# A change to a kernel

A Trainium2 kernel in Tile. Each change is traced through the code before it is run; then its result is given, and at the end why.

## The inputs

From the reference program:

~~~python
D_MODEL = 1024
BATCH = 1
SEQ = 128
DEPTH = 1
DEC_BATCH = 1
DEC_SEQ = 512
PAST_LEN = 128
GRID_W = 64
NA_HEADS = 8
HEAD_DIM = 64
NA_WIDTH = NA_HEADS * HEAD_DIM
WIN_R = 8
WIN_C = 16
ROPE_BASE = 10000.0
DN_HEADS = 8
DN_DK = 64
DN_DV = 64
DN_QK_WIDTH = DN_HEADS * DN_DK
DN_V_WIDTH = DN_HEADS * DN_DV
DN_CONV_CH = 2 * DN_QK_WIDTH + DN_V_WIDTH
CONV_W = 5
CHUNK = 64
D_FF = 4 * D_MODEL
N_MOD = 6
EPS = 1e-6
NEG_INF = -1e30
IN_SIZES = (NA_WIDTH, NA_WIDTH, NA_WIDTH, DN_CONV_CH, 2 * DN_HEADS, 2 * DN_HEADS, DN_V_WIDTH, D_MODEL, D_MODEL)
IN_COLS = 3 * NA_WIDTH + DN_CONV_CH + 4 * DN_HEADS + DN_V_WIDTH + 2 * D_MODEL
kernel_name = 'neighbourhood_deltanet_flow_step'
_drawn_inputs = setup_inputs
def setup_inputs(seed: int = 0) -> dict:
    key = jax.random.key(seed)
    ks = jax.random.split(key, 24)
    f32 = jnp.float32
    def nrm(k, shape, s):
        return jax.random.normal(k, shape, f32) * s
    dt = jnp.exp(jax.random.uniform(ks[16], (DEPTH, 2, DN_HEADS), f32, math.log(1e-3), math.log(1e-1)))
    return {
        'x_prompt': nrm(ks[0], (BATCH, SEQ, D_MODEL), 1.0),
        'x_sample': nrm(ks[1], (DEC_BATCH, DEC_SEQ, D_MODEL), 1.0),
        'c': nrm(ks[2], (DEC_BATCH, D_MODEL), 1.0),
        'cache_na_k': nrm(ks[3], (DEC_BATCH, DEPTH, NA_HEADS, PAST_LEN, HEAD_DIM), 1.0),
        'cache_na_v': nrm(ks[4], (DEC_BATCH, DEPTH, NA_HEADS, PAST_LEN, HEAD_DIM), 1.0),
        'state_delta': nrm(ks[5], (DEC_BATCH, DEPTH, 2, DN_HEADS, DN_DK, DN_DV), DN_DK ** -0.5),
        'c_ctx': nrm(ks[6], (D_MODEL,), 1.0),
        'w_ada': nrm(ks[7], (DEPTH, D_MODEL, N_MOD * D_MODEL), 0.5 * D_MODEL ** -0.5),
        'b_ada': nrm(ks[8], (DEPTH, N_MOD * D_MODEL), 0.02),
        'norm_pre1': 1.0 + nrm(ks[9], (DEPTH, D_MODEL), 0.05),
        'norm_post1': 1.0 + nrm(ks[10], (DEPTH, D_MODEL), 0.05),
        'norm_pre2': 1.0 + nrm(ks[11], (DEPTH, D_MODEL), 0.05),
        'norm_post2': 1.0 + nrm(ks[12], (DEPTH, D_MODEL), 0.05),
        'w_in': nrm(ks[13], (DEPTH, D_MODEL, IN_COLS), D_MODEL ** -0.5),
        'conv_w': nrm(ks[14], (DEPTH, CONV_W, DN_CONV_CH), CONV_W ** -0.5),
        'a_log': jnp.log(jax.random.uniform(ks[15], (DEPTH, 2, DN_HEADS), f32, 1.0, 16.0)),
        'dt_bias': dt + jnp.log(-jnp.expm1(-dt)),
        'dn_norm': 1.0 + nrm(ks[17], (DEPTH, DN_DV), 0.05),
        'na_rpb': nrm(ks[18], (DEPTH, NA_HEADS, 2 * WIN_R - 1, 2 * WIN_C - 1), 0.02),
        'w_ao': nrm(ks[19], (DEPTH, NA_WIDTH, D_MODEL), NA_WIDTH ** -0.5),
        'w_do': nrm(ks[20], (DEPTH, DN_V_WIDTH, D_MODEL), DN_V_WIDTH ** -0.5),
        'w_out': nrm(ks[21], (DEPTH, D_MODEL, D_MODEL), D_MODEL ** -0.5),
        'w_ff1': nrm(ks[22], (DEPTH, D_MODEL, D_FF), D_MODEL ** -0.5),
        'w_ff2': nrm(ks[23], (DEPTH, D_FF, D_MODEL), D_FF ** -0.5),
    }
def setup_inputs(seed=0):
    import zlib
    import numpy as np
    out = dict(_drawn_inputs(seed))
    spreads = {}
    factors = {'norm_post1': 3.523,
     'norm_pre2': 3.638,
     'norm_post2': 4.072,
     'dn_norm': 3.936,
     'na_rpb': 200.0,
     'cache_na_k': 2.699}
    for name, (base, spread) in spreads.items():
        noise = np.random.default_rng([zlib.crc32(name.encode()), seed]).standard_normal(out[name].shape)
        drawn = base * np.exp(spread * noise) if base else spread * noise
        out[name] = __import__('jax').numpy.asarray(drawn.astype(out[name].dtype))
    for name, factor in factors.items():
        out[name] = (out[name] * factor).astype(out[name].dtype)
    return out
~~~

## The kernel

This version passes the check below. Parts that the changes do not touch are left out, as marked.

~~~python
from contextlib import ExitStack
import numpy as np
import concourse.bass as bass
import concourse.tile as tile
from concourse import mybir
from concourse._compat import with_exitstack
F32 = mybir.dt.float32
F32R = mybir.dt.float32r
BF16 = mybir.dt.bfloat16
I32 = mybir.dt.int32
AF = mybir.ActivationFunctionType
ALU = mybir.AluOpType
AX = mybir.AxisListType
PSUM = bass.MemoryType.PSUM
P = 128
# ... lines 16 to 18 left out
HP = 4
EPS = 1e-6
NEG = -1e30
TILES = [(0, 128), (128, 128), (256, 128), (384, 128), (512, 128)]
HALVES = [(0, 320), (320, 320)]
FILL = ("qv", "vqmqmqmqmqmqmqmgmgagagagagagagaggagggggg")
PAIRS = [(0, 0), (1, 4), (2, 3), (3, 2), (4, 1)]
_CW = {}
def _const_arrays():
    p = np.arange(128)
    loc = p % 64
    same = (p[:, None] // 64) == (p[None, :] // 64)
    f64 = np.arange(64)
# ... lines 32 to 40 stand in the diff
            ("blk2", ((p[:, None] % 32) // 16) == np.arange(2)[None, :]),
            ("s16", (p[:, None] % 16) < np.arange(16)[None, :]),
            ("i16", (p[:, None] % 16) == np.arange(16)[None, :]),
            ("sel", (p[:, None] % 32) == np.arange(2)[None, :]),
        ],
        [
            ("m_gt", same & (p[:, None] > p[None, :])),
            ("m_ge", same & (p[:, None] >= p[None, :])),
            ("m_lt", same & (p[:, None] < p[None, :])),
            ("m_le", same & (p[:, None] <= p[None, :])),
# ... lines 51 to 56 stand in the diff
    for i, parts in enumerate(packs):
        off = 0
        out = []
        for n, a in parts:
            a = np.asarray(a, np.float32)
            _CW[n] = (i, off, a.shape[1])
            off += a.shape[1]
            out.append(a)
        res.append(np.ascontiguousarray(np.concatenate(out, 1)))
    return res
_CONST = _const_arrays()
def _rope_tables():
    nf = 16
    inv = np.float32(10000.0) ** (-np.arange(nf, dtype=np.float32) / np.float32(nf))
    pos = np.arange(512)
    cos = np.zeros((64, 512), np.float32)
    sin = np.zeros((64, 512), np.float32)
    for half, pp in ((0, pos // 64), (1, pos % 64)):
# ... lines 75 to 80 left out
    return np.concatenate([np.tile(cos, (2, 1)), np.tile(sin, (2, 1))], 1).astype(np.float32)
@with_exitstack
def body(ctx: ExitStack, tc: tile.TileContext, I, O, dbg=None):
    nc = tc.nc
    dbg = dbg or {}
    V, S, G, PE = nc.vector, nc.scalar, nc.gpsimd, nc.tensor
    def dump(name, ap):
        if name in dbg:
            nc.sync.dma_start(dbg[name], ap)
    cpool = ctx.enter_context(tc.tile_pool(name="cpool", bufs=1))
    wpool = ctx.enter_context(tc.tile_pool(name="wpool", bufs=4))
    pp = ctx.enter_context(tc.tile_pool(name="pp", bufs=2, space=PSUM))
    def ps_mm():
        return pp.tile([P, 512], F32, tag="mm", name="ps_mm", bufs=2)
    def ps_tp():
        return pp.tile([P, 512], F32, tag="tp", name="ps_tp", bufs=2)
    def ps_tb():
        return pp.tile([P, 512], F32, tag="tb", name="ps_tb", bufs=1)
    tcnt = [0]
    def ps_t3():
        tcnt[0] += 1
        return ps_tp() if tcnt[0] % 3 else ps_tb()
    def ps_st(i):
        return pp.tile([P, 512], F32, tag=f"st{i}", name=f"ps_st{i}", bufs=1)
    cst = [cpool.tile([P, _CONST[0].shape[1]], F32, tag="cst", name="cst"), None]
    nc.scalar.dma_start(cst[0], I["consts0"])
    def C(n):
        i, o, w = _CW[n]
        return cst[i][:, o : o + w]
# ... lines 110 to 114 left out
        V.tensor_scalar(i, x.bitcast(I32), 1, None, op0=ALU.logical_shift_right)
# ... lines 116 to 128 left out
        raw = pool[0].tile([P, 1024], F32, tag=tag, name="raw", bufs=pool[1])
# ... lines 130 to 132 left out
    def split(raw, kt, n, pool=None, eng=V):
        pool = pool or wpool
        hi = pool.tile([P, 1024], F32R, tag="whi", name="whi")
        lo = pool.tile([P, 1024], F32R, tag="wlo", name="wlo")
        S.copy(hi, raw)
        eng.tensor_tensor(lo, raw, hi.bitcast(F32), op=ALU.subtract)
# ... lines 139 to 160 left out
    with tc.tile_pool(name="small0", bufs=1) as sp0:
# ... lines 162 to 166 left out
        S.activation(th0, c2, AF.Tanh, scale=0.5)
        V.memset(csl, 0.0)
        V.scalar_tensor_tensor(th0, th0, 1.0, c2, op0=ALU.add, op1=ALU.mult)
        V.tensor_scalar(csl[:, :, 0:2], th0.rearrange("p (k r) -> p k r", r=2), 0.5, None, op0=ALU.mult)
    def ada_rows(c, pool):
        raws = [load_raw(I["w_ada"][c, :, i * 1024 : i * 1024 + 1024], tag=t).rearrange("p (k n) -> p k n", k=4)
                for i, t in enumerate(("whi", "wlo") if pool is gp else ("raw", "raw"))]
        ps = ps_mm()
# ... lines 175 to 179 left out
        S.copy(rows, ps[:, :256])
        return rows
    def ada_cols(rows, kk, dst, bcol, nsel, pool):
        pc = ps_mm()
        for i in range(2):
            PE.matmul(pc[:, 2 * i : 2 * i + 2], rows[:, i * 128 : i * 128 + 128], C("sel"), start=True, stop=True)
        V.tensor_scalar(dst[:, 0, kk], pc[:, 0:2], b_ada[:, bcol + kk : bcol + kk + 1], None, op0=ALU.add)
        t = pool.tile([P, 2], F32, tag="adat", name="adat", bufs=2)
        V.tensor_scalar(t, pc[:, 2:4], b_ada[:, bcol + 8 + kk : bcol + 9 + kk], 1.0, op0=ALU.add, op1=ALU.add)
        V.tensor_scalar(dst[:, 1, kk], t, npre[:, nsel * 8 + kk : nsel * 8 + kk + 1], None, op0=ALU.mult)
    def ada_gate(rows, which, j, pool):
        pc = ps_mm()
        PE.matmul(pc[:2, :256], C("sel"), rows, start=True, stop=True)
        gb, gn = [pool.tile([2, 256], F32, tag="gth", name="gbn", bufs=3) for i in range(2)]
        for i, x in enumerate((gb, gn)):
            nc.sync.dma_start(x, I["gate_c"][which, j, i])
        V.tensor_tensor(gb, gb, pc[:2, :256], op=ALU.add)
        V.tensor_tensor(gb, gb, gn, op=ALU.mult)
        nc.sync.dma_start(g_d[which, :, j * 256 : j * 256 + 256], gb)
    def gate_bcast(which, pool):
        gB = pool.tile([P, 2, D], F32, tag="gB", name="gB", bufs=1)
        for r in range(2):
            nc.scalar.dma_start(gB[:, r], g_d[which, r : r + 1, :].to_broadcast([P, D]))
        return gB
    hctx = ExitStack()
    hpool = hctx.enter_context(tc.tile_pool(name="hpool", bufs=1))
    hhi = hpool.tile([P, KT, T], F32R, tag="hhi", name="hhi")
    hlo = hpool.tile([P, KT, T], F32R, tag="hlo", name="hlo")
    gctx = ExitStack()
    gp = gctx.enter_context(tc.tile_pool(name="gp", bufs=3, side="right", reuse_waits="tile"))
    rctx = ExitStack()
    tk = rctx.enter_context(tc.tile_pool(name="tk", bufs=1))
    ba = tk.tile([P, 5, 32], F32, tag="ba", name="ba")
    kqS = tk.tile([P, 2, HP, 644], F32, tag="kqS", name="kqS")
# ... lines 214 to 233 stand in the diff
    with tc.tile_pool(name="xp", bufs=1, side="right") as xp:
        xh = [kqS.rearrange("p i a c -> p (i a c)")[:, i * 2560 : i * 2560 + 2560].rearrange("p (t c) -> p t c", t=5)
              for i in range(2)]
        xTs = [y.rearrange("p t c -> p (t c)").rearrange("p (k c) -> p k c", k=4) for y in (vt, kt)]
        xT = [y[:, k] for y in xTs for k in range(4)]
        rawp[:] = [xp, 6]
        with tc.manual_schedule(engines={mybir.EngineType.SP}):
            for t in range(5):
                for i in range(2):
                    nc.sync.dma_start(xh[i][:, t], I["x"][t, :, i * 512 : i * 512 + 512])
            ss = xp.tile([P, 5, 2], F32, tag="ss", name="ss")
            for a, b in ((0, 2), (2, 4), (4, 5)):
# ... lines 246 to 253 left out
                for t in range(a, b):
                    for i in range(2):
# ... lines 256 to 259 left out
                        (S.copy if i == 0 else V.tensor_copy)(xTs[i][:, :, t * 128 : t * 128 + 128], ps.rearrange("p (k c) -> p k c", k=4))
            zps = [ps_st(0), ps_st(1), ps_st(2), ps_tp(), ps_tp()]
            zw = [None] * 4
            AHEAD = 2
            for kk in range(KT + AHEAD):
                if kk in (1, 5):
                    for i in range(2):
                        zw[kk // 4 * 2 + i] = load_raw(I["w_z"][kk // 4 * 2 + i], pool=(cv, 4))
# ... lines 268 to 272 left out
                if k % 2 == 0:
                    zh, zl = split(zw[k // 2], 2, 512, eng=G)
                hf = xp.tile([P, T], F32, tag="sq", name="hf", bufs=3)
                for r, sl in ((0, slice(0, 128)), (1, slice(128, 640))):
                    S.activation(hhi[:, k, sl], xT[k][:, sl], AF.Identity,
                                 scale=mod1[:, 1, k, r : r + 1], bias=mod1[:, 0, k, r : r + 1])
                    V.tensor_scalar(hf[:, sl], xT[k][:, sl], mod1[:, 1, k, r : r + 1], mod1[:, 0, k, r : r + 1],
                                    op0=ALU.mult, op1=ALU.add)
                V.tensor_tensor(hlo[:, k], hf, hhi[:, k].bitcast(F32), op=ALU.subtract)
                for t in range(5):
                    a, w = TILES[t]
                    ah, al, bh, bl = hhi[:, k, a : a + w], hlo[:, k, a : a + w], zh[:, k % 2], zl[:, k % 2]
# ... lines 285 to 291 stand in the diff
    dump("hhi", hhi.bitcast(F32))
    dump("hlo", hlo.bitcast(F32))
    def tok_pairs(t, w):
        a, n = TILES[t]
        return [(hhi[:, k, a : a + n], hlo[:, k, a : a + n], *w[k]) for k in range(KT)]
    def feat_pairs(whi, wlo, half):
        a, w = HALVES[half]
        return [(whi[:, k], wlo[:, k], hhi[:, k, a : a + w], hlo[:, k, a : a + w]) for k in range(KT)]
    TS = [0] + [132 + 128 * t for t in range(4)]
    rawp[:] = [cv, 4]
    behind.append(lastd[0])
    for t in range(5):
        ps = zps[t]
        zz = cv.tile([P, 512], F32, tag="zz", name="zz", bufs=2)
        zt = cv.tile([P, 512], F32, tag="zt", name="zt", bufs=2)
        S.activation(zt, ps, AF.Tanh, scale=0.5)
        V.scalar_tensor_tensor(zz, zt, 1.0, ps, op0=ALU.add, op1=ALU.mult)
        G.tensor_tensor(zz, zz, dnw, op=ALU.mult)
        nc.scalar.dma_start(z_d[:, t], zz)
    wba = cv.tile([P, KT, 32], F32, tag="wba", name="wba")
    with tc.issue_after(lastd[0]):
        nc.sync.dma_start(wba, I["w_ba"])
    baT = cv.tile([P, T], F32, tag="baT", name="baT")
    for half in range(2):
        a, w = HALVES[half]
        ps = ps_mm()
        for k2 in range(2):
            for i, y in enumerate((hhi, hlo)):
# ... lines 320 to 323 left out
        S.copy(baT[:, a : a + w], ps[:, :w])
    ps = ps_mm()
    for t in range(5):
        a, w = TILES[t]
        PE.matmul(ps[:, 32 * t : 32 * t + 32], baT[:, a : a + w], C("sel32"), start=True, stop=True)
    S.copy(ba.rearrange("p t c -> p (t c)"), ps[:, :160])
    S.activation(ab[:, 32:48], ab[:, 0:16], AF.Exp)
    t1 = cv.tile([P, 5, 16], F32, tag="t1", name="t1")
    t2 = cv.tile([P, 5, 16], F32, tag="t2", name="t2")
    t3 = cv.tile([P, 5, 16], F32, tag="t3", name="t3")
    V.tensor_scalar(t1, ba[:, :, 0:16], -1.0, 80.0, op0=ALU.mult, op1=ALU.min)
    S.activation(t1, t1, AF.Exp)
    V.tensor_scalar(t1, t1, 1.0, None, op0=ALU.add)
    V.reciprocal(beta, t1)
    V.tensor_tensor(t1, ba[:, :, 16:32], ab[:, 16:32].unsqueeze(1).to_broadcast([P, 5, 16]), op=ALU.add)
    V.scalar_tensor_tensor(t2, t1, -1.0, t1, op0=ALU.mult, op1=ALU.max)
    S.activation(t2, t2, AF.Exp, scale=-1.0)
    V.tensor_scalar(t3, t2, 2.0, None, op0=ALU.add)
    V.reciprocal(t3, t3)
    V.tensor_tensor(t2, t2, t3, op=ALU.mult)
    V.tensor_tensor(t3, t2, t2, op=ALU.mult)
    po = cv.tile([P, 5, 16], F32, tag="po", name="po")
    V.tensor_scalar(po, t3, 2.0 / 17, 2.0 / 15, op0=ALU.mult, op1=ALU.add)
    for n in (13, 11, 9, 7, 5, 3, 1):
        V.tensor_tensor(po, po, t3, op=ALU.mult)
        V.tensor_scalar(po, po, 2.0 / n, None, op0=ALU.add)
    V.tensor_tensor(po, po, t2, op=ALU.mult)
# ... lines 351 to 365 stand in the diff
                  start=True, stop=True)
    S.activation(E4.rearrange("p a t h -> p (a t h)"), pe4[:, :160], AF.Exp)
    pg = ps_tp()
    for par in range(2):
        PE.matmul(pg[:, par * 80 : par * 80 + 80], C(f"h{par}"), gg.rearrange("p t h -> p (t h)"), start=True, stop=True)
    pgv = pg[:, :160].rearrange("p (r t d h) -> p r t d h", r=2, t=5, d=2)
    for hq in range(2):
        hs = slice(64 * hq, 64 * hq + 64)
        for par in range(2):
# ... lines 375 to 386 stand in the diff
        V.memset(b[:, 130:134], 0.0)
        V.memset(b[:, 646:648], 0.0)
    ss = cb.tile([P, 5, 8], F32, tag="ss", name="ss")
    vT = cb.tile([P, HP, 644], F32, tag="vT", name="vT")
    o, _ = _CW["h0"][1:]
    halves2 = cst[1][:, o + 127 : o + 129]
    for x in range(3):
        sT = (kqS[:, 1], kqS[:, 0], vT)[x]
        pss = ps_tb() if x == 0 else None
        for hp in range(HP):
            mt = 4 * x + hp
            whi, wlo = load_w(I["w_dn"][mt], KT, 128, eng=G)
# ... lines 399 to 402 left out
            S.copy(b[:, 2:130], ps0[:, 0:128])
            S.copy(b[:, 134:326], ps0[:, 128:320])
            S.copy(b[:, 326:646], ps1[:, :320])
            y = cb.tile([P, 644], F32, tag="y", name="y", bufs=2)
# ... lines 407 to 410 left out
            ty = cb.tile([P, 644], F32, tag="ty", name="ty", bufs=1)
            S.activation(ty, y, AF.Tanh, scale=0.5)
            V.scalar_tensor_tensor(sT[:, hp], ty, 1.0, y, op0=ALU.add, op1=ALU.mult)
            if x == 0:
                s2 = cb.tile([P, 644], F32, tag="s2", name="s2", bufs=2)
                S.activation(s2, sT[:, hp], AF.Square)
                for t in range(5):
                    PE.matmul(pss[:, 8 * t + 2 * hp : 8 * t + 2 * hp + 2], s2[:, TS[t] : TS[t] + 128], halves2, start=True, stop=True)
        for t in range(5) if x else ():
            ps = ps_t3()
# ... lines 421 to 427 stand in the diff
                S.activation(s2, ps, AF.Square)
                V.tensor_reduce(ss[:, t], s2.rearrange("p (h d) -> p h d", h=8), axis=AX.X, op=ALU.add)
        if x < 2:
            s4 = cb.tile([P, 40], F32, tag="s4", name="s4")
            V.tensor_scalar(s4, ss.rearrange("p t h -> p (t h)") if x else pss[:, :40], 4 * EPS, None, op0=ALU.add)
# ... lines 433 to 447 stand in the diff
            for par in range(2):
                sl = slice(64 * par, 64 * par + 64)
# ... lines 450 to 459 stand in the diff
    dctx = ExitStack()
    dpx = ExitStack()
    dp = dpx.enter_context(tc.tile_pool(name="dp", bufs=1, side="right", reuse_waits="tile"))
    dn = dctx.enter_context(tc.tile_pool(name="dn", bufs=1, reuse_waits="tile"))
# ... lines 464 to 480 stand in the diff
        return dp.tile([P, 512], F32, tag="tmp", name=name, bufs=2)
    def transpose4(src, out, ps=None):
        ps = ps_tp() if ps is None else ps
# ... lines 484 to 498 stand in the diff
    HS = [slice(0, 64), slice(64, 128)]
    def grams(m):
        res = [ps_tp().rearrange("p (i a d) -> p i a d", i=2, a=4) for hq in range(2)]
        for hp in range(HP):
            for par in range(2):
                a = TS[m] + 64 * par
                for hq, hs in enumerate(HS):
                    PE.matmul(res[hq][HS[par], :, hp], kqS[hs, 0, hp, a : a + 64], kqS[hs, :, hp, a : a + 64], start=True, stop=True)
        return res
    QD = [slice(32 * i, 32 * i + 32) for i in range(4)]
    seen = set()
    gr_d = tc.dram_tile([4, P, 1024], F32, name="gr_d")
    def prep(mf, mb, buf):
# ... lines 512 to 527 stand in the diff
                    nc.scalar.dma_start(gst.rearrange("p q i a d -> p (q i a d)"), gr_d[m - 1])
                    gr = [gst[:, hq] for hq in range(2)]
                else:
                    gr = grams(m)
                    if mf != mb:
                        for hq in range(2):
                            S.copy(gst[:, hq], gr[hq])
                        nc.scalar.dma_start(gr_d[m - 1], gst.rearrange("p q i a d -> p (q i a d)"))
            for hq in range(2):
                V.tensor_tensor(hq_view(U[:, d])[:, hq], gr[hq][:, 0], hq_view(DB)[:, hq], op=ALU.mult)
            kq = dn.tile([P, 512], F32, tag="KQD", name=f"KQD{d}", bufs=4)
            for hq in range(2):
                V.tensor_tensor(hq_view(kq)[:, hq], gr[hq][:, 1], hq_view(Dm)[:, hq], op=ALU.mult)
            KQD.append(kq)
            if d == 0:
                yield
        U5 = U.rearrange("p d (h b c) -> p b (d h) c", h=8, b=4)
        Ud = dp.tile([P, 16, 16], F32, tag="Ud", name="Ud")
        V.tensor_scalar(Ud, U5[:, 0], C("blk")[:, 0:1], None, op0=ALU.mult)
        for b in range(1, 4):
            V.scalar_tensor_tensor(Ud, U5[:, b], C("blk")[:, b : b + 1], Ud, op0=ALU.mult, op1=ALU.add)
        V.tensor_tensor(Ud, Ud, C("s16").unsqueeze(1).to_broadcast([P, 16, 16]), op=ALU.mult)
        Y = dp.tile([P, 16, 16], F32, tag="Yd", name="Yd")
        V.tensor_copy(Y, C("i16").unsqueeze(2).to_broadcast([P, 16, 16]))
        for q in range(15, 0, -1):
            w = 16 - q
            tq = dp.tile([P, 16, 16], F32, tag="tq", name="tq")
            V.stream_shuffle(tq[:, q:, :].rearrange("p c u -> p (c u)"), Y[:, q:, :].rearrange("p c u -> p (c u)"),
                             [q] * 16 + [16 + q] * 16)
            V.tensor_tensor(tq[:, q:, :], tq[:, q:, :], Ud[:, :, q].unsqueeze(1).to_broadcast([P, w, 16]), op=ALU.mult)
            V.tensor_tensor(Y[:, q:, :], Y[:, q:, :], tq[:, q:, :], op=ALU.subtract)
        Yp = dp.tile([P, 16, 32], F32, tag="Yp", name="Yp", bufs=2)
        Yx = Y.rearrange("p c u -> p u c")
        for b in range(2):
            V.tensor_scalar(Yp[:, :, 16 * b : 16 * b + 16], Yx, C("blk2")[:, b : b + 1], None, op0=ALU.mult)
        Zp = dp.tile([P, 16, 32], F32, tag="Zp", name="Zp")
        flat = lambda t: t.rearrange("p u c -> p (u c)")
        V.transpose(flat(Zp), flat(Yp))
        yield
        pg_ = ps_tb()
# ... lines 568 to 573 left out
        Gm = dp.tile([P, 16, 32], F32, tag="Gm", name="Gm")
        S.copy(flat(Gm), pg_)
        yield
        pc_ = ps_tb()
# ... lines 578 to 581 left out
        V.tensor_tensor(Yp[:, :, 16:32], Yp[:, :, 16:32], pc_.rearrange("p (u c) -> p u c", u=16)[:, :, 16:32], op=ALU.subtract)
        Zp = dp.tile([P, 16, 32], F32, tag="Zq", name="Zq")
        V.transpose(flat(Zp), flat(Yp))
        yield
        pg2 = ps_tb()
        for u in range(16):
            d, h = u // 8, u % 8
            for par in range(2):
                r1, r2 = QD[2 * par], QD[2 * par + 1]
                PE.matmul(pg2[r2, u * 32 : u * 32 + 32], U[r1, d, h * 64 + 32 : h * 64 + 64], Zp[r1, u], start=True, stop=True,
                          tile_position=(64 * par, 64 * par + 32))
        Gm = dp.tile([P, 16, 32], F32, tag="Gm", name="Gm")
        for par in range(2):
            r2 = QD[2 * par + 1]
            S.copy(flat(Gm)[r2], pg2[r2])
        yield
        pc2 = ps_tb()
        for h in range(8):
            for par in range(2):
                r1, r2 = QD[2 * par], QD[2 * par + 1]
                PE.matmul(pc2[r1, h * 32 : h * 32 + 32], Gm[r2, h], Yp[r2, h], start=True, stop=True,
                          tile_position=(64 * par + 32, 64 * par))
                PE.matmul(pc2[r2, h * 32 : h * 32 + 32], Yp[r2, 8 + h], Gm[r2, 8 + h], start=True, stop=True,
                          tile_position=(64 * par + 32, 64 * par + 32))
        YZ = [YZb[d][buf] for d in range(2)]
        for qd in range(4):
            c0 = 32 * (qd % 2)
            V.tensor_copy(h8(YZ[0])[QD[qd], :, c0 : c0 + 32], Yp[QD[qd], 0:8])
            S.copy(h8(YZ[1])[QD[qd], :, c0 : c0 + 32], Zp[QD[qd], 8:16])
        for par in range(2):
            r1, r2 = QD[2 * par], QD[2 * par + 1]
            S.activation(h8(YZ[0])[r1, :, 32:64], pc2[r1, :256].rearrange("p (h c) -> p h c", h=8), AF.Copy, scale=-1.0)
            S.activation(h8(YZ[1])[r2, :, 0:32], pc2[r2, :256].rearrange("p (h c) -> p h c", h=8), AF.Copy, scale=-1.0)
        prs.append(dict(YZ=YZ, KQD=KQD, m=(mf, mb)))
    def halves(si, m):
        a = si % 2
        return [(slice(64 * a, 64 * a + 64), m[0]), (slice(64 - 64 * a, 128 - 64 * a), m[1])]
# ... lines 619 to 632 stand in the diff
            ps = [ps_st(2 * hq).rearrange("p (i a d) -> p i a d", i=2, a=4) for hq in range(2)]
            for i in range(2):
                for hp in range(HP):
                    for d in range(2):
                        a = TS[m[d]] + ts[d].start
                        for hq, hs in enumerate(HS):
                            PE.matmul(ps[hq][ts[d], i, hp], kqS[hs, i, hp, a : a + 64], St[hs, d, hp], start=True, stop=True)
            kS = dn.tile([P, 512], F32, tag="kS", name="kS", bufs=1)
            for hq in range(2):
                V.tensor_tensor(hq_view(kS)[:, hq], ps[hq][:, 0], bhq(fx[2], hq), op=ALU.mult)
            V.tensor_tensor(r, r, kS, op=ALU.subtract)
            yield
        pv = ps_st(1)
        for h in range(8):
            hc = slice(h * 64, h * 64 + 64)
            for d in range(2):
                PE.matmul(pv[ts[d], hc], pr["YZ"][d][ts[d], hc], r[ts[d], hc], start=True, stop=True)
        if not last:
            vd = dn.tile([P, 512], F32, tag="vd", name="vd", bufs=1)
            V.tensor_tensor(h8(vd), h8(pv), bch(fx[1]), op=ALU.mult)
        vn = dn.tile([P, 512], F32, tag="vn", name="vn", bufs=1)
# ... lines 654 to 666 stand in the diff
                nc.scalar.dma_start(ot[sl], o_d[mm, sl])
            if St is not None:
                G.tensor_tensor(ot, ot, qS, op=ALU.add)
        yield
        if not last:
            pS = [ps_st(2 * d)[:, :256].rearrange("p (a d) -> p a d", a=4) for d in range(2)]
            for hp in range(HP):
                for hq, hs in enumerate(HS):
                    hc = slice(128 * hp + 64 * hq, 128 * hp + 64 * hq + 64)
                    for d in range(2):
                        PE.matmul(pS[d][hs, hp], kt[ts[d], m[d], hc], vd[ts[d], hc], start=True, stop=True)
            for d in range(2):
                if St is not None:
                    V.tensor_tensor(Sn[:, d], Sn[:, d], pS[d], op=ALU.add)
                else:
                    S.copy(Sn[:, d], pS[d])
            st[0] = Sn
        o1 = ps_st(1)
        for h in range(8):
            hc = slice(h * 64, h * 64 + 64)
            for d in range(2):
                PE.matmul(o1[ts[d], hc], pr["KQD"][d][ts[d], hc], vn[ts[d], hc], start=True, stop=True)
        if not first:
            V.tensor_tensor(ot, ot, o1, op=ALU.add)
        elif St is not None:
            V.tensor_tensor(ot, qS, o1, op=ALU.add)
        else:
            S.copy(ot, o1)
        if first:
# ... lines 696 to 702 stand in the diff
        s8 = dn.tile([P, 8], F32, tag="fs8", name="fs8", bufs=2)
        V.tensor_reduce(s8, h8(fz), axis=AX.X, op=ALU.add)
        V.tensor_tensor(s8, s8, rq2, op=ALU.mult)
        V.tensor_scalar(s8, s8, EPS, None, op0=ALU.add)
        rs = newton_rsqrt(dn, s8, 8, "fo")
        V.tensor_tensor(rs, rs, rq, op=ALU.mult)
        zt = dn.tile([P, 512], F32, tag="fzt", name="fzt")
        for sl, mm in hv:
            nc.scalar.dma_start(zt[sl], z_d[sl, mm])
        G.tensor_tensor(h8(zt), h8(zt), bch(rs), op=ALU.mult)
        V.tensor_tensor(ot, ot, zt, op=ALU.mult)
        yield
        yield
        yield
        oT = dn.tile([P, HP, 128], F32, tag="fzt", name="oT")
        transpose4(ot, oT)
        for sl, mm in hv:
            a = TILES[mm][0]
            nc.scalar.dma_start(od_d[:, :, a + sl.start : a + sl.stop].rearrange("a p t -> p a t"), oT[:, :, sl])
    def fill_v(c):
        w = load_tok(I["w_v"][c], 256)
        cs = slice(c * 256, c * 256 + 256)
        for t in range(5):
# ... lines 726 to 728 left out
            S.copy(vv[:, :256], ps[:, :256])
# ... lines 730 to 732 left out
            yield
    def fill_qk(i):
        hp, mi = i // 2, i % 2
        whi, wlo = load_w(I["w_qk"][i], KT, 128)
        for half in range(2):
# ... lines 738 to 740 left out
            S.activation(vv, ps[:, :320], AF.Copy, scale=(-0.125 if mi == 0 else 1.0))
            nc.sync.dma_start(qk_d[hp, mi, :, half * 320 : half * 320 + 320], vv)
            if mi == 1 and half == 0:
                nc.sync.dma_start(O["kc"][hp], vv[:, 0:128])
            yield
    def fill_gate(j):
        whi, wlo = load_w(I["w_gate"][j], KT, 128)
        for half in range(2):
# ... lines 749 to 751 left out
            S.activation(th, ps[:, :320], AF.Tanh, scale=0.5)
            nc.sync.dma_start(gt_d[j, :, half * 320 : half * 320 + 320], th)
            yield
    def fill_mod(i):
        rows = ada_rows(8 + i, gp)
        yield lambda: ada_cols(rows, i, mod2, 24, 1, gp)
    def fill_ada(i):
        rows = ada_rows(16 + i, gp)
        yield lambda: ada_gate(rows, i // 4, i % 4, gp)
    def dense(kinds):
# ... lines 762 to 764 left out
        for ch in kinds:
            i = cnt[ch]
            cnt[ch] += 1
            for new in fns[ch](i):
# ... lines 769 to 771 left out
                yield
# ... lines 773 to 775 left out
    prs, fin = [], []
    def ahead(offset, *gens):
        with tc.high_priority(offset=offset):
            for g in gens:
                next(g, None)
    for _ in dense(FILL[0]):
        pass
    with tc.manual_schedule(engines={mybir.EngineType.PE}):
        units = dense(FILL[1])
        fins = []
        def slot(*parts):
            for off, g in parts:
                ahead(off, g)
            fins.extend(fin)
            fin.clear()
            for f in fins:
                ahead(3000, f)
# ... lines 793 to 809 stand in the diff
                for i in range(0 if st[0] is not None else 1, 3):
                    slot((5000, s_))
# ... lines 812 to 819 stand in the diff
                    for hq, hs in enumerate(HS):
                        nc.scalar.dma_start(so[hq, :, d], st[0][hs, d])
                st[0] = dn.tile([P, 2, HP, 64], F32, tag="S", name="S0", bufs=2)
                for d in range(2):
                    for hq, hs in enumerate(HS):
                        nc.scalar.dma_start(st[0][hs, d], si_[hq, :, d])
            if n < 3:
# ... lines 827 to 833 stand in the diff
            slot()
    for _ in units:
        pass
    dump("od", od_d)
    behind.clear()
    dctx.close()
    rctx.close()
    lctx = ExitStack()
    mctx = ExitStack()
    mb = mctx.enter_context(tc.tile_pool(name="mb", bufs=1, reuse_waits="tile"))
    brh = [None, mb.tile([P, HP, T], F32R, tag="aoh", name="aoh")][::-1]
    brl = [None, mb.tile([P, HP, T], F32R, tag="aol", name="aol")][::-1]
    dop = mb.tile([P, KT, T], F32, tag="dop", name="dop")
    mg = mctx.enter_context(tc.tile_pool(name="mg", bufs=1, reuse_waits="tile"))
    mcx = ExitStack()
    mc = mcx.enter_context(tc.tile_pool(name="mc", bufs=1, reuse_waits="tile"))
    with (
        tc.tile_pool(name="at0", bufs=2, side="right", reuse_waits="tile") as at0,
        tc.tile_pool(name="at", bufs=2, side="right", reuse_waits="tile") as at,
    ):
        def load_vw(hp):
            vw = at.tile([P, 4, 2, 256], F32, tag="vw", name="vw", bufs=1)
            for b in range(4):
                for kt in range(2):
                    nc.scalar.dma_start(vw[:, b, kt], v_rc[4 * kt : 4 * kt + 4, W0[b] : W0[b] + 32, hp * 128 : hp * 128 + 256])
# ... lines 859 to 863 left out
        nc.scalar.dma_start(rope, I["rope"])
        ckT = at0.tile([P, HP, 128], F32, tag="ckT", name="ckT", bufs=1)
        nc.scalar.dma_start(ckT, I["ckT"])
        cvt = at0.tile([P, 512], F32, tag="cvt", name="cvt", bufs=1)
        nc.scalar.dma_start(cvt, I["cv"])
# ... lines 869 to 875 left out
        for hp in range(HP):
            if hp == 2:
# ... lines 878 to 965 left out
    if True:
        brh[1] = mc.tile([P, HP, T], F32R, tag="doh", name="doh")
        brl[1] = mc.tile([P, HP, T], F32R, tag="dol", name="dol")
        for hp in range(HP):
# ... lines 970 to 973 left out
        for i in (1, 0):
            if i == 0:
                mcx.close()
                gctx.close()
                fr = lctx.enter_context(tc.tile_pool(name="fr", bufs=5, side="right", reuse_waits="tile"))
                rawp[:] = [fr, 5]
                mp = lctx.enter_context(tc.tile_pool(name="mp", bufs=1, side="right", reuse_waits="tile"))
                mhi = mp.tile([P, 5, KT, 128], F32R, tag="mhi", name="mhi")
                mlo = mp.tile([P, 5, KT, 128], F32R, tag="mlo", name="mlo")
                woA = octx.enter_context(tc.tile_pool(name="woA", bufs=3, side="right", reuse_waits="tile"))
            for c in range(4):
# ... lines 985 to 987 left out
                for mi in range(2):
# ... lines 989 to 991 left out
                    for t0, t1 in TG:
                        sl = slice(t0 * 128, t1 * 128)
# ... lines 994 to 1007 left out
    h2p = lctx.enter_context(tc.tile_pool(name="h2p", bufs=1, reuse_waits="tile"))
    h2f = h2p.tile([P, 5, KT, 128], F32, tag="h2f", name="h2f")
    with (
        octx,
        tc.tile_pool(name="woB", bufs=5, side="right", reuse_waits="tile") as woB,
        tc.tile_pool(name="my", bufs=2, reuse_waits="tile") as my,
    ):
        gB1 = gate_bcast(0, my)
        load_wo(5, woB)
        for t in range(5):
# ... lines 1018 to 1033 left out
            for i in range(2):
                sl = slice(i * 512, i * 512 + 512)
# ... lines 1036 to 1056 left out
    fa = lctx.enter_context(tc.tile_pool(name="ffa", bufs=1, reuse_waits="tile"))
# ... lines 1058 to 1074 left out
    def ff1_first():
        c = f_tiles()
        w = {q: load_w(I["w_ff1"][0, i], 4, 256) for q, i in (((0, 0), 0), ((1, 0), 3), ((0, 1), 1), ((1, 1), 2))}
        for t0, t1 in TG:
            for fb in range(4):
# ... lines 1080 to 1085 left out
                rl = sm("rl")
# ... lines 1087 to 1098 left out
        def prod(raw, B, ps, first=True):
# ... lines 1100 to 1132 left out
        G.tensor_tensor(S2, A12, S2, op=ALU.add)
# ... lines 1134 to 1154 left out
        def op(name, x, neg=False):
# ... lines 1156 to 1188 left out
        def prod(name, w, ps, dst, first=True, new=False):
# ... lines 1190 to 1211 left out
        G.tensor_tensor(T2, B21, T2, op=ALU.add)
# ... lines 1213 to 1219 left out
    tpl = tctx.enter_context(tc.tile_pool(name="tpl", bufs=1, side="right", reuse_waits="tile"))
# ... lines 1221 to 1250 left out
    with tc.tile_pool(name="fin", bufs=2, side="right", reuse_waits="tile") as fin_:
        gB2 = gate_bcast(1, fin_)
        w = {(kh, nh): split(w2_raw(7, kh, nh), 2, 512) for nh in range(2) for kh in range(2)}
        for blk in (None, (0, 0), (1, 0), (0, 1), (1, 1)):
# ... lines 1255 to 1283 left out
            for i in range(2):
                sl = slice(i * 512, i * 512 + 512)
# ... lines 1286 to 1348 left out
def kernel(**inputs):
# ... lines 1350 to 1353 left out
    arrays, I, O = {}, {}, {}
    for n, v in a.items():
        arrays[f"in_{n}_dram"] = v
        I[n] = nc.dram_tensor(f"in_{n}_dram", v.shape, mybir.dt.from_np(v.dtype), kind="ExternalInput").ap()
    for n, s in _OUT.items():
        O[n] = nc.dram_tensor(f"out_{n}_dram", s, F32, kind="ExternalOutput").ap()
# ... lines 1360 to 1373 left out
~~~

## The check

Each version is built for the chip and then run in the instruction-level simulator with its race detector on. The run must end, and the outputs must be finite and agree with the reference within bounds. A version can fail by a data race, a semaphore race, a deadlock, NaN or inf, wrong values, a read of memory that it has not written, or a refusal by the build. The simulator fills memory that was never written with NaN and refuses most reads of bytes that still belong to an earlier tile. Tile gives a tile its slot at its first write; tiles of one tag take their slots in the order in which the code first writes them, while other ready work may be reordered; a deadlock over slots is found when the kernel is built.

## Change 1, to the kernel above

~~~diff
--- before.py
+++ after.py
@@ -32,9 +32,6 @@
     packs = [
         [
             ("ident", np.eye(128)),
-            ("mv_le", loc[:, None] <= f64[None, :]),
-            ("mv_lt", loc[:, None] < f64[None, :]),
-            ("mv_ge", loc[:, None] >= f64[None, :]),
             ("neg_up", NEG * (loc[:, None] > f64[None, :])),
             ("neg_lo", NEG * (loc[:, None] < f64[None, :])),
             ("blk", (loc[:, None] // 16) == np.arange(4)[None, :]),
@@ -51,6 +48,8 @@
             ("sel32", (p[:, None] % 32) == np.arange(32)[None, :]),
             ("h0", np.repeat(p[:, None] < 64, 128, 1)),
             ("h1", np.repeat(p[:, None] >= 64, 128, 1)),
+            ("rl", np.concatenate([(p[:, None] < 48) & (p[None, :] // 64 == p[:, None] % 16 // 8),
+                                   (p[:, None] >= 48) & (p[:, None] % 8 == np.arange(512)[None, :] // 64)], 1)),
         ],
     ]
     res = []
@@ -214,20 +213,21 @@
     kt = tk.tile([P, 5, 512], F32, tag="kt", name="kt")
     vt = tk.tile([P, 5, 512], F32, tag="vt", name="vt")
     beta = tk.tile([P, 5, 16], F32, tag="beta", name="beta")
-    ghi = tk.tile([P, 5, 16], F32R, tag="ghi", name="ghi")
-    glo = tk.tile([P, 5, 16], F32R, tag="glo", name="glo")
     E4 = tk.tile([P, 4, 5, 8], F32, tag="E4", name="E4")
     bp = tk.tile([P, 5, 16], F32, tag="bp", name="bp")
     EgS = tk.tile([P, 10, 2, 4], F32, tag="EgS", name="EgS")
-    SX = tk.tile([P, 10, 6, 8], F32, tag="SX", name="SX")
+    SX = tk.tile([P, 10, 5, 8], F32, tag="SX", name="SX")
     rq2 = tk.tile([P, 10, 8], F32, tag="rq2", name="rq2")
     z_d = tc.dram_tile([P, 5, 512], F32, name="z_d")
     qk_d = tc.dram_tile([HP, 2, P, T], F32, name="qk_d")
     v_d = tc.dram_tile([5, P, 512], F32, name="v_d")
+    vs_d = tc.dram_tile([2, 5, P, 512], F32, name="vs_d")
+    rl_d = tc.dram_tile([10, 72, 640], F32, name="rl_d")
     cvx = ExitStack()
     cv = cvx.enter_context(tc.tile_pool(name="cv", bufs=1, side="right", reuse_waits="tile"))
     rawp[:] = [cv, 4]
-    cst[1] = cv.tile([P, _CONST[1].shape[1]], F32, tag="cst1", name="cst1")
+    n1 = _CW["rl"][1]
+    cst[1] = cv.tile([P, n1], F32, tag="cst1", name="cst1")
     dnw = cv.tile([P, 512], F32, tag="dnw", name="dnw")
     ab = cv.tile([P, 64], F32, tag="ab", name="ab")
     cw = cv.tile([P, 60], F32, tag="cw", name="cw")
@@ -285,7 +285,7 @@
                     PE.matmul(zps[t], ah, bh, start=(k == 0), stop=False)
                     PE.matmul(zps[t], ah, bl, start=False, stop=False)
                     PE.matmul(zps[t], al, bh, start=False, stop=(k == KT - 1))
-            nc.sync.dma_start(cst[1], I["consts1"])
+            nc.sync.dma_start(cst[1], I["consts1"][:, :n1])
             nc.sync.dma_start(dnw, I["dn_norm_b"])
             nc.sync.dma_start(ab[:, 0:32], I["a_dt"])
             nc.sync.dma_start(cw, I["conv_c"])
@@ -351,15 +351,8 @@
     V.scalar_tensor_tensor(po, t1, 0.0, po, op0=ALU.max, op1=ALU.add)
     gg = cv.tile([P, 5, 16], F32, tag="gg", name="gg")
     V.scalar_tensor_tensor(gg, po, -1.0, ab[:, 32:48].unsqueeze(1).to_broadcast([P, 5, 16]), op0=ALU.mult, op1=ALU.mult)
-    S.copy(ghi, gg)
-    V.tensor_tensor(glo, gg, ghi.bitcast(F32), op=ALU.subtract)
     dump("gg", gg)
     dump("beta", beta)
-    mskr = tk.tile([P, 3, 128], F32R, tag="mskr", name="mskr")
-    MR = {}
-    for i, n in enumerate(("m_gt", "m_ge", "m_lt")):
-        S.copy(mskr[:, i], C(n))
-        MR[n] = mskr[:, i]
     pe4 = ps_tp()
     for i, (m, d) in enumerate((("m_le", 0), ("m_gt", 0), ("m_ge", 1), ("m_lt", 1))):
         PE.matmul(pe4[:, i * 40 : i * 40 + 40].rearrange("p (t h) -> p t h", t=5), C(m), gg[:, :, d * 8 : d * 8 + 8],
@@ -375,12 +368,37 @@
             S.activation(EgS[hs, par : par + 9 : 2, 0], pgv[hs, par, :, 0, hq::2], AF.Exp)
             S.activation(EgS[hs, 1 - par, 1], pgv[hs, par, 0, 1, hq::2], AF.Exp)
             S.activation(EgS[hs, 3 - par : 10 - par : 2, 1][:, ::-1], pgv[hs, par, 1:5, 1, hq::2], AF.Exp)
+    for md in range(10):
+        nc.sync.dma_start(rl_d[md], I["consts1"][0:72, n1 : n1 + 640])
+    with tc.tile_pool(name="ca", bufs=1, side="right", reuse_waits="tile") as ca:
+        for d, m in enumerate(("m_le", "m_ge")):
+            pa = [ps_tp(), ps_tp()]
+            for t in range(5):
+                PE.matmul(pa[t // 4][0:8, t % 4 * 128 : t % 4 * 128 + 128], gg[:, t, 8 * d : 8 * d + 8], C(m), start=True, stop=True)
+            a0 = ca.tile([8, 640], F32, tag="a0", name="a0")
+            S.copy(a0[:, 0:512], pa[0][0:8])
+            S.copy(a0[:, 512:640], pa[1][0:8, 0:128])
+            for i in range(3):
+                ap = ca.tile([8, 2, 640], F32R, tag="ap", name="ap", bufs=3)
+                S.copy(ap[:, 0], a0)
+                S.mul(ap[:, 1], a0, -1.0)
+                if i < 2:
+                    V.tensor_tensor(a0, a0, ap[:, 0].bitcast(F32), op=ALU.subtract)
+                av = ap.bitcast(F32).rearrange("h e (m t) -> h e m t", m=5)
+                dst = rl_d[5 * d : 5 * d + 5].rearrange("m r c -> m (r c)")
+                for par in range(2):
+                    o = (16 * i + 8 * par) * 640 + 128
+                    nc.sync.dma_start(dst[:, o : o + 8 * 704].rearrange("m (h x) -> h m x", x=704)[:, :, 0:64],
+                                      av[:, 0, :, 64 * par : 64 * par + 64])
+                o = (48 + 8 * i) * 640
+                nc.sync.dma_start(dst[:, o : o + 8 * 640].rearrange("m (h x) -> h m x", x=640)[:, :, 0:128], av[:, 1])
     cbx = ExitStack()
     cb = cbx.enter_context(tc.tile_pool(name="cb", bufs=1, side="right", reuse_waits="tile"))
-    SF, SB = [cb.tile([P, 5, 6, 8], F32, tag=n, name=n) for n in ("SF", "SB")]
+    SF, SB = [cb.tile([P, 5, 5, 8], F32, tag=n, name=n) for n in ("SF", "SB")]
     V.memset(SB[:, :, 0], 1.0)
     for x, i, j in ((SB, 1, 3), (SF, 2, 0), (SF, 3, 0), (SB, 3, 2)):
         G.tensor_copy(x[:, :, i], E4[:, j])
+    vsc = cb.tile([P, 2, 5, 8], F32, tag="vsc", name="vsc")
     cvb = [cb.tile([P, 648], F32, tag=f"cvb{i}", name=f"cvb{i}") for i in range(2)]
     for b in cvb:
         V.memset(b[:, 0:2], 0.0)
@@ -421,7 +439,11 @@
             for hp in range(HP):
                 PE.transpose(ps[:, hp * 128 : hp * 128 + 128], sT[:, hp, TS[t] : TS[t] + 128], ident)
             if x == 2:
-                S.activation(vt[:, t], ps, AF.Copy, scale=0.5)
+                for d in range(2):
+                    vs = cb.tile([P, 644], F32, tag="s2", name="vs", bufs=2)[:, :512]
+                    V.tensor_tensor(vs.rearrange("p (h d) -> p h d", h=8), ps.rearrange("p (h d) -> p h d", h=8),
+                                    vsc[:, d, t].unsqueeze(2).to_broadcast([P, 8, 64]), op=ALU.mult)
+                    nc.sync.dma_start(vs_d[d, t], vs)
             else:
                 S.copy(kt[:, t], ps)
                 s2 = cb.tile([P, 644], F32, tag="s2", name="s2", bufs=2)[:, :512]
@@ -433,15 +455,15 @@
             rs = newton_rsqrt(cb, s4, 40, "l2", post=(0.0625 if x == 0 else 1.0)).rearrange("p (t h) -> p t h", t=5)
             if x == 0:
                 for y in (SF, SB):
-                    G.tensor_copy(y[:, :, 5], rs)
+                    G.tensor_copy(y[:, :, 4], rs)
                 continue
             bb = bp.rearrange("p t (e h) -> p e t h", e=2)
             for d in range(2):
                 G.tensor_tensor(bb[:, d], beta[:, :, 8 * d : 8 * d + 8], rs, op=ALU.mult)
-            G.tensor_copy(SB[:, :, 4], bb[:, 1])
+            V.tensor_scalar(vsc[:, 1], bb[:, 1], 0.5, None, op0=ALU.mult)
+            V.scalar_tensor_tensor(vsc[:, 0], s4.rearrange("p (t h) -> p t h", t=5), 0.5, rs, op0=ALU.mult, op1=ALU.mult)
             for d in range(2):
                 G.tensor_tensor(bb[:, d], bb[:, d], rs, op=ALU.mult)
-            G.tensor_tensor(SF[:, :, 4], s4.rearrange("p (t h) -> p t h", t=5), rs, op=ALU.mult)
             G.tensor_copy(SF[:, :, 0], bb[:, 0])
             G.tensor_tensor(SF[:, :, 1], bb[:, 0], E4[:, 1], op=ALU.mult)
             G.tensor_tensor(SB[:, :, 2], bb[:, 1], E4[:, 2], op=ALU.mult)
@@ -450,10 +472,9 @@
                 G.tensor_copy(SX[sl, par : par + 9 : 2], SF[sl])
                 G.tensor_copy(SX[sl, 1 - par], SB[sl, 0])
                 G.tensor_copy(SX[sl, 3 - par : 10 - par : 2][:, ::-1], SB[sl, 1:5])
-            V.scalar_tensor_tensor(rq2, SX[:, :, 5], 4.0 / 64, SX[:, :, 5], op0=ALU.mult, op1=ALU.mult)
+            V.scalar_tensor_tensor(rq2, SX[:, :, 4], 4.0 / 64, SX[:, :, 4], op0=ALU.mult, op1=ALU.mult)
     cbx.close()
     cvx.close()
-    dump("vt", vt)
     od_d = tc.dram_tile([HP, P, T], F32, name="od_d")
     o_d = tc.dram_tile([5, P, 512], F32, name="o_d")
     gt_d = tc.dram_tile([16, P, T], F32, name="gt_d")
@@ -464,17 +485,16 @@
     rawp[:] = [gp, 2]
     idb = dn.tile([P, 128], BF16, tag="idb", name="idb")
     V.tensor_copy(idb, ident)
-    negb = dn.tile([P, 2, 64], BF16, tag="negb", name="negb")
+    negb = dn.tile([P, 3, 64], BF16, tag="negb", name="negb")
     V.tensor_copy(negb[:, 0], C("neg_up"))
     V.tensor_copy(negb[:, 1], C("neg_lo"))
+    V.tensor_scalar(negb[:, 2], C("neg_up"), -1.0, None, op0=ALU.mult)
     YZb = [[dn.tile([P, 512], F32, tag=f"YZ{d}{i}", name=f"YZ{d}{i}") for i in range(2)] for d in range(2)]
     for d in range(2):
         for i in range(2):
             V.memset(YZb[d][i], 0.0)
     def bch(ap):
         return ap.unsqueeze(2).to_broadcast([P, 8, 64])
-    def bcm(name):
-        return C(name).unsqueeze(1).to_broadcast([P, 8, 64])
     def h8(ap):
         return ap.rearrange("p (h d) -> p h d", h=8)
     def tmp(name):
@@ -484,15 +504,11 @@
         for hp in range(HP):
             PE.transpose(ps[:, hp * 128 : hp * 128 + 128], src[:, hp * 128 : hp * 128 + 128], ident)
         S.copy(out.rearrange("p a b -> p (a b)"), ps)
-    def decay(m, d, mv, stat, lower):
-        ps = ps_tb() if (m, d) == (0, 1) else ps_tp()
-        for i, g in enumerate((ghi, glo)):
-            W = dp.tile([P, 512], F32R, tag="W", name="W", bufs=2)
-            G.tensor_tensor(h8(W), bcm(mv), bch(g.bitcast(F32)[:, m, d * 8 : d * 8 + 8]), op=ALU.mult)
-            PE.matmul(ps, MR[stat], W, start=(i == 0), stop=False)
-        PE.matmul(h8(ps), idb, negb[:, lower].unsqueeze(1).to_broadcast([P, 8, 64]), start=False, stop=True)
+    def decay(rl, neg, ps, scale=1.0):
+        PE.matmul(ps, rl[:, 0:128], rl[:, 128:640], start=True, stop=False)
+        PE.matmul(h8(ps), idb, negb[:, neg].unsqueeze(1).to_broadcast([P, 8, 64]), start=False, stop=True)
         Dm = tmp("Dm")
-        S.activation(Dm, ps, AF.Exp)
+        S.activation(Dm, ps, AF.Exp, scale=scale)
         return Dm
     def hq_view(ap):
         return ap.rearrange("p (a q d) -> p q a d", a=4, q=2)
@@ -512,16 +528,22 @@
         U = dp.tile([P, 2, 512], F32, tag="U", name="U", bufs=2)
         KQD = []
         gr = None
+        rls = [dp.tile([72, 640], F32R, tag="RL", name="RL", bufs=2) for d in range(2)]
+        for d, m in ((0, mf), (1, mb)):
+            nc.scalar.dma_start(rls[d].bitcast(F32), rl_d[5 * d + m])
+        yield
         for d, m in ((0, mf), (1, mb)):
             known = m in seen
             if not known:
                 seen.add(m)
-            Dm = decay(m, d, "mv_le" if d == 0 else "mv_lt", "m_gt" if d == 0 else "m_ge", 0)
+            Dm = decay(rls[d], 2 * d, ps_tb() if (m, d) == (0, 1) else ps_tp(), 1.0 - 2 * d)
             DB = tmp("DB")
-            G.tensor_tensor(h8(DB), h8(Dm), bch(bp[:, m, d * 8 : d * 8 + 8]), op=ALU.mult)
+            for h in range(8):
+                hc = slice(64 * h, 64 * h + 64)
+                S.activation(DB[:, hc], Dm[:, hc], AF.Copy, scale=bp[:, m, 8 * d + h : 8 * d + h + 1])
             if d == 1:
                 yield
-                Dm = decay(m, 1, "mv_ge", "m_lt", 1)
+                Dm = decay(rls[1], 1, ps_tp())
             if gr is None or mf != mb:
                 gst = dp.tile([P, 2, 2, 4, 64], F32, tag="gst", name="gst")
                 if known:
@@ -619,14 +641,14 @@
     def rhs(si, m):
         r = dn.tile([P, 512], F32, tag="r", name="r", bufs=2)
         for d, (sl, mm) in enumerate(halves(si, m)):
-            G.tensor_tensor(h8(r)[sl], h8(vt[:, mm])[sl], bch(SX[:, si, 4])[sl], op=ALU.mult)
+            nc.scalar.dma_start(r[sl], vs_d[d, mm, sl])
         return r
     def step(si, pr, r, st, first, last=False):
         m = pr["m"]
         St = st[0]
         hv = halves(si, m)
         ts = [h[0] for h in hv]
-        fx = [SX[:, si, i] for i in range(6)]
+        fx = [SX[:, si, i] for i in range(5)]
         def bhq(f, hq):
             return f[:, hq::2].unsqueeze(2).to_broadcast([P, 4, 64])
         if St is not None:
@@ -654,13 +676,14 @@
         V.tensor_tensor(h8(vn), h8(pv), bch(fx[0]), op=ALU.mult)
         if St is not None:
             qS = dn.tile([P, 512], F32, tag="qS", name="qS", bufs=1)
-            for hq in range(2):
-                V.tensor_tensor(hq_view(qS)[:, hq], ps[hq][:, 1], bhq(fx[3], hq), op=ALU.mult)
+            for h in range(8):
+                S.activation(qS[:, 64 * h : 64 * h + 64], ps[h % 2][:, 1, h // 2], AF.Copy, scale=fx[3][:, h : h + 1])
         if not last:
             Sn = dn.tile([P, 2, HP, 64], F32, tag="S", name="S", bufs=2)
             if St is not None:
-                G.tensor_tensor(Sn.rearrange("p e a d -> p (e a) d"), St.rearrange("p e a d -> p (e a) d"),
-                                bch(EgS[:, si].rearrange("p e a -> p (e a)")), op=ALU.mult)
+                for d in range(2):
+                    for hp in range(HP):
+                        S.activation(Sn[:, d, hp], St[:, d, hp], AF.Copy, scale=EgS[:, si, d, hp : hp + 1])
         ot = dn.tile([P, 512], F32, tag="ot", name="ot", bufs=2)
         if not first:
             for sl, mm in hv:
@@ -696,7 +719,7 @@
             for sl, mm in hv:
                 nc.scalar.dma_start(o_d[mm, sl], ot[sl])
         else:
-            fin.append(finish_o(ot, hv, fx[5], rq2[:, si]))
+            fin.append(finish_o(ot, hv, fx[4], rq2[:, si]))
     def finish_o(ot, hv, rq, rq2):
         fz = dn.tile([P, 512], F32, tag="fz", name="fz")
         S.activation(fz, ot, AF.Square)
@@ -793,17 +816,18 @@
             ahead(4000, units)
         preps = [prep(*PAIRS[n], n % 2) for n in range(5)]
         for n in (0, 1):
+            ahead(3000, preps[n])
             for _ in range(3):
                 slot((3000, preps[n]))
         for _ in range(6):
             slot()
         for _ in range(4):
-            slot((3000, preps[0]))
-        slot()
+            slot((4500, preps[0]))
         st = [None]
         r = rhs(0, PAIRS[0])
         for n in range(5):
             P1, P2 = [preps[i] if i < 5 else iter(()) for i in (n + 1, n + 2)]
+            ahead(3000, P2)
             for a in range(2):
                 si = 2 * n + a
                 s_ = step(si, prs[n], r, st, (a == 0) if n == 0 else n <= 2, si == 9)
@@ -812,8 +836,6 @@
                     if i == 1 and si < 9:
                         with tc.high_priority(offset=4500):
                             r = rhs(si + 1, PAIRS[(si + 1) // 2])
-                    if n == 4 and i == 2:
-                        slot()
             if n == 0:
                 so, si_ = [x.rearrange("(e k) (a q v) -> q k e a v", e=2, q=2, v=64) for x in (O["st"], I["state"])]
                 for d in range(2):
@@ -827,7 +849,7 @@
                 slot((3000, P2))
             if n < 4:
                 for i in range(4):
-                    slot((3000, P1), *([(3000, P2)] if i < 2 else []))
+                    slot((4500, P1), *([(3000, P2)] if i < 2 else []))
             if n == 3:
                 dpx.close()
         for _ in range(3):
~~~

### Trace

1. Hunks in order.
   - Constants: `mv_le`, `mv_lt`, `mv_ge` go. `rl` [128, 640] ends pack 1.
   - Tiles: `ghi`, `glo` go; `SX` has 5 fields; `vs_d` and `rl_d` are new in DRAM; `cst[1]` has `n1` columns.
   - `consts1` load is sliced to `n1`.
   - The `ghi`/`glo` split and `mskr` go.
   - New pool `ca` (tags `a0`, `ap`) uses two `tp` PSUM tiles per direction and DMAs into `rl_d`. `SF`, `SB` shrink; `vsc` is new.
   - The x == 2 branch writes `vs` (tag `s2`) and DMAs it to `vs_d`.
   - Field 5 becomes field 4; `vsc` gets its values.
   - `negb` gets a third plane; `bcm` goes.
   - `decay` takes `rl`, a mask index, a PSUM tile and a scale.
   - `prep` gets `RL` tiles (bufs 2), one more yield, `DB` on ScalarE and new PSUM choices.
   - `rhs` becomes two DMAs; `qS` and `Sn` move to ScalarE; the slot loop changes.

2. Constants. `n1 = _CW["rl"][1]` is the offset of the last part, so every other pack-1 name lies below it. `rl_d[md]` takes `I["consts1"][0:72, n1 : n1 + 640]`, all 72 rows and 640 columns, so no byte of it stays unwritten. The uses of the removed `mv_*` names visible here are all in removed lines.

3. Do the writes into `rl_d` hit the right cells? For i = 0, par = 0, o = 128: head h starts at 128 + 704h, which is row h, column 128 + 64h. For i = 2, par = 1, o = 40·640 + 128 = 25728; the slice ends at 31360, below 46080. The negated part for i = 2 begins at 64·640 and ends at exactly 46080. Row 16i + 8par + h has left value 1 where p // 64 == par; row 48 + 8i + h has right value 1 where c // 64 == h. The product is a[64par + f, h] − a[p, h]. The cells are right.

4. Does the decay keep its value? For d = 0, `m_le` gives an inclusive prefix sum, so A(f) − A(p) sums p < k ≤ f, as the old `mv_le` with `m_gt` did. For d = 1, `m_ge` gives a suffix sum R; the first decay uses scale −1 and plane 2, giving the sum over p ≤ k < f and −1e30 above the mask. The second uses R(f) − R(p) with `neg_lo`, the sum over f ≤ k < p. Three F32R parts carry `a0`; `S.mul` reads `a0` before VectorE subtracts, an overlap Tile orders. The algebra agrees.

5. The values path. At x == 1, `vsc[:, 1]` is 0.5·bb[1], written before the second multiplication of `bb` by `rs`, and `vsc[:, 0]` is 0.5·s4·rs. These are the old factor 0.5 times the old field 4. The x == 2 loop reads them afterwards. `rhs` reads `vs_d[d, mm, sl]`, with the same direction, tile and half that SX[:, si, 4] selected. `SF` and `SB` fields 0 to 4 are all written. `fx[4]` is the old `fx[5]`. That path closes.

6. Operands. `qS` reads PSUM and `Sn` SBUF on ScalarE with [P, 1] scales, and the Trainium skill's page on ScalarE allows both. `rls` is loaded through `.bitcast(F32)`, so the HWDGE queue casts nothing. K = 72 starts at partition 0. `RL` adds 5120 bytes to `dp` and `W` frees 4096; `tk` loses about 2.4 KB, so growth is not at issue.

7. Does each prep still finish? The yields are now: after the load, at the end of d = 0, inside d = 1, after `Zp`, after `Gm`, after `Zq`, after the second `Gm`: seven, so eight calls. preps[0] gets 1 + 3 + 4 = 8. preps[1] gets 4, then 4 as `P1` at n = 0. preps[2] gets 1 + 1 + 2 as `P2`, then 4. preps[4] ends at n = 3 before `dpx.close()`. Two `RL` tiles per prep are read by its fourth call, before the next prep's load. The count holds.

8. PSUM slots in the decays. `ps_tp` has tag `tp` with `bufs=2`; `ps_tb` has tag `tb` with `bufs=1`. The old function chose `ps = ps_tb() if (m, d) == (0, 1) else ps_tp()` inside, so it governed both decays of d = 1 at m = 0. The new first call keeps that choice as an argument, but the second reads `decay(rls[1], 1, ps_tp())` with no condition. Does anything hold `tp` there?

9. Take preps[0], `PAIRS[0] = (0, 0)`. At d = 0, 0 is not in `seen`; the decay takes one `tp` tile, which `S.activation` frees. `gr is None`, `known` is False, so `gr = grams(m)`, whose `res` takes two `ps_tp()` tiles: both slots. As `mf == mb`, nothing copies them to `gst`; `gr` stays in PSUM.

10. At d = 1 the first decay uses `tb`. Then comes the second, with a third `tp` tile. Its first write is the matmul `PE.matmul(ps, rl[:, 0:128], ...)`, which needs a slot freed by `res[0]`. `gr is None or mf != mb` is False, so `gr` is not replaced. After the decay, `U[:, 1]` reads `gr[hq][:, 0]`, and `kq` reads `gr[hq][:, 1]` times `hq_view(Dm)[:, hq]`, for both hq. Here `Dm` is the result of that very decay.

11. Can another order break this? `res[0]` is released after its last reader, the d = 1 `kq` multiply. That multiply needs `Dm`, `Dm` needs the exponential of the third `tp` tile, and that tile needs the slot of `res[0]`. `res[1]` is held by the same product at hq = 1. The edges are data dependencies and a two-slot limit, so priorities cannot undo them. For mixed pairs the gram products are copied or loaded into `gst` after the second decay, so only (0, 0) closes the ring, and it is the first prep.

12. Weighing: tables, factors and call counts agree with the old arithmetic. The unconditional `ps_tp()` for (0, 0) forms a cycle over the two `tp` slots on every schedule, met while the kernel is being built. The forecast is a deadlock over slots.

Verdict before the run: it deadlocks (chance of passing: 3 in 100).

### Result

The version deadlocked.

~~~text
DeadlockException: Deadlock detected!
Tile whi_2660 (needed by I-2662, InstTensorCopy from kernel.py::136) is waiting for a slot of tag 'whi' (without tag= or offset=, a tile's tag is its name) of pool 'wpool' (bufs=4); all of that tag's slots are held by raw_2643, whi_2167, whi_2173, whi_2582.
Tile raw_2998 (needed by I-2999, InstDMACopy from kernel.py::130) is waiting for a slot of tag 'raw' (without tag= or offset=, a tile's tag is its name) of pool 'gp' (bufs=2); all of that tag's slots are held by raw_2658, raw_2742.
Tile RL_2361 (needed by I-2363, InstDMACopy from kernel.py::533) is waiting for a slot of tag 'RL' (without tag= or offset=, a tile's tag is its name) of pool 'dp' (bufs=2); all of that tag's slots are held by RL_2124, RL_2360.
Tile r_3367 (needed by I-3368, InstDMACopy from kernel.py::644) is waiting for a slot of tag 'r' (without tag= or offset=, a tile's tag is its name) of pool 'dn' (bufs=2); all of that tag's slots are held by r_3112, r_3158.
Tile ps_tp_2248 (needed by I-2249, InstMatmult from kernel.py::508) is waiting for a slot of tag 'tp' of pool 'pp' (bufs=2); all of that tag's slots are held by ps_tp_2142, ps_tp_2143.
Tile Yd_3755 (needed by I-3756, InstTensorCopy from kernel.py::573) is waiting for a slot of tag 'Yd' (without tag= or offset=, a tile's tag is its name) of pool 'dp' (bufs=1); all of that tag's slots are held by Yd_2513.
If the tiles on a line above must be live at the same time, raise bufs= for their tag or give some of them another tag.
  line 1382, in kernel: with tile.TileContext(nc, schedule_with_timeline_sim=True) as tc:
~~~

## Trying a fix

Steps 8 to 11 found it: `ps_tp_2248` is the tile of `decay(rls[1], 1, ps_tp())` for pair (0, 0), and `ps_tp_2142` and `ps_tp_2143` are the `grams(0)` tiles in `res`. A repair must restore the `tb` choice for this second decay.

~~~diff
--- before.py
+++ after.py
@@ -544,5 +544,5 @@
             if d == 1:
                 yield
-                Dm = decay(rls[1], 1, ps_tp())
+                Dm = decay(rls[1], 1, ps_tb() if m == 0 else ps_tp())
             if gr is None or mf != mb:
                 gst = dp.tile([P, 2, 2, 4, 64], F32, tag="gst", name="gst")
~~~

The one `tb` slot is free once the first d = 1 decay's exponential has read it, and that exponential needs no d = 1 gram product, so the ring opens. `RL_2124` is then released, and `RL_2361` can load. Mixed pairs keep `tp`, where their grams come later. The remaining risk is a fault hidden behind the deadlock, such as the many strided transfers into `rl_d` or the moved prep calls; no count found in the printed lines points to one. Chance of passing: 85 in 100.

The patched version passed the check.

The run confirms that the `tb` choice on the second decay removes the deadlock and that no further fault showed in the check; the patched version was not run on a chip. The patch cures the fault for the check and keeps the whole change. What it gives up is small: for (0, 0) alone, both d = 1 decays share the one `tb` slot, as they did before the change. No other printed decay needs the same mend. The words "must restore" above are too strong: reading the gram products of (0, 0) from an SBUF copy would break the same ring, though that was not run. The words "their grams come later" hold only for the grams of d = 1; those of d = 0 come before both d = 1 decays, but their readers need only the d = 0 decay.

## Why change 1 failed

The rule that decides is Tile's slot limit: tag `tp` has `bufs=2`, so a third tile waits for the last reader of one that is held, and a cycle of such waits is reported at the build. Before the change, `ps = ps_tb() if (m, d) == (0, 1) else ps_tp()` stood inside `decay` and covered both calls at d = 1.

On a chip. The build stops while the instructions are being ordered, so no program exists and nothing reaches a chip.

The trace in hindsight. Steps 9 to 11 decided it. One detail in step 11 is false: for mixed pairs the products are "copied or loaded into `gst` after the second decay". At d = 0 that happens after the only decay of that direction, and for an unseen tile `gr` stays in PSUM: `U` and `kq` read it there, and the `gst` copy only feeds `gr_d`. Mixed pairs escape because `gr` is taken anew at d = 1, after both decays of that direction. The patched version leaves the lines that steps 2 to 7 cleared unchanged and passes.

To carry over. When a change moves the choice of a tile's tag out of a helper to its call sites, check every call site for the old special case, and count the tiles of that tag still held by a reader that needs the new call's result.
